# Four-layer conditioned network with gated-delta, LRU and HGRN mixers

A Trainium2 kernel in Tile, and a series of changes to it. Each change is traced through the code, then its result is given.

The kernel runs up to four layers over 512 tokens held as eight [128, 512] tiles: a mixer (`gdn`, `lru` or `hgrn`), its output projection and a gated feed-forward block. Weights stream in the order of `plan`: `load` puts a raw tile in SBUF, `fetch` splits it into an F32R high part and remainder, and `dense` sums three TensorE products per contraction tile in PSUM. ScalarE evaluates exponentials, logarithms and gates, VectorE does most elementwise work and the scans, and GpSimd takes some SBUF multiplies and the index masks. Pools with tagged slots hold the tiles. Dependencies tracked per tile order the engines, and `behind` adds scheduling edges so that a PSUM group's first matmul stays first.

## The inputs

The reference program's inputs, by name, type and shape:

~~~text
x: float32 [1, 256, 1024]
c: float32 [1, 1024]
ctx: float32 [1, 256, 1024]
c_ctx: float32 [1024]
ada_w: float32 [4, 1024, 6144]
ada_b: float32 [4, 6144]
norm_mix: float32 [4, 1024]
norm_ffn: float32 [4, 1024]
norm_final: float32 [1024]
ffn_w1: float32 [4, 1024, 2816]
ffn_w3: float32 [4, 1024, 2816]
ffn_w2: float32 [4, 2816, 1024]
gdn_w_in: float32 [2, 1024, 4128]
gdn_conv: float32 [2, 4, 3072]
gdn_a_log: float32 [2, 2, 8]
gdn_dt_bias: float32 [2, 2, 8]
gdn_norm: float32 [2, 128]
gdn_w_out: float32 [2, 1024, 1024]
lru_w_in: float32 [1, 1024, 2048]
lru_conv_w: float32 [1, 4, 1024]
lru_conv_b: float32 [1, 1024]
lru_w_r: float32 [1, 2, 8, 128, 128]
lru_b_r: float32 [1, 2, 1024]
lru_w_i: float32 [1, 2, 8, 128, 128]
lru_b_i: float32 [1, 2, 1024]
lru_lambda: float32 [1, 2, 1024]
lru_w_out: float32 [1, 1024, 1024]
hg_w_in: float32 [1, 1024, 5120]
hg_lb_logits: float32 [4, 1024]
hg_norm: float32 [1, 128]
hg_w_out: float32 [1, 1024, 1024]
~~~

## The kernel

This version passes the check below. Parts that the changes do not touch are left out, as marked.

~~~python
import numpy as np
import concourse.bass as bass
from concourse import mybir
from concourse.masks import make_identity
F32 = mybir.dt.float32
F32R = mybir.dt.float32r
BF16 = mybir.dt.bfloat16
U32 = mybir.dt.uint32
AF = mybir.ActivationFunctionType
ALU = mybir.AluOpType
PSUM = bass.MemoryType.PSUM
DRAM = bass.MemoryType.DRAM
P = 128
KT = 8
T = 512
TC = 256
DEPTH = 4
NH = 8
HB = 22
EPS = 1e-6
GRID_W = 64
ROWS = 4
GROUPS = ((0, 8), (8, 8), (16, 6))
LRU_GROUPS = ((0, 1), (2, 3), (4, 5), (6, 7))
PRM = {}
def _layout():
    at = 0
    fields = [("c", 8), ("cc", 8)]
    fields += [(f"ada{i}", 48) for i in range(DEPTH)]
# ... lines 30 to 34 left out
    for name, w in fields:
        PRM[name] = (at, w)
        at += w
    return at
NP_ = _layout()
class Net:
    def __init__(self, tc, I, out, layers=(0, 1, 2, 3), dump=None):
        self.tc, self.nc, self.I, self.out = tc, tc.nc, I, out
        self.layers, self.dump = layers, dump
        self.serial, self.ph = 0, "c"
    def nm(self, s):
        self.serial += 1
        return f"{self.ph}_{s}_{self.serial}"
    AHEAD, AHEAD_RAW = 2, 4
    def plan(self):
        out = []
        for i in self.layers:
            if i % 3 == 0:
                j = i // 3
                g = lambda nb: ("w_gin", (j, nb), 1024)
                out.append(("w_gab", (j,), 512))
                out += [g(nb) for h in range(NH) for nb in (8 + h, h)]
                out += [g({"v": 16, "z": 24}[f] + h) for part in self.gdn_fill() for f, h in part]
                out += [("w_gout", (j, n), 1024) for n in range(KT)]
            elif i % 3 == 1:
                for blks in LRU_GROUPS:
                    out += [("w_lin", (8 + b,), 1024) for b in blks] + [("w_lin", (b,), 1024) for b in blks if b < 7]
                    out.append(("w_lg", (blks[0] // 2,), 1024))
                out.append(("w_lin", (7,), 1024))
                out += [("w_lout", (0, n), 1024) for n in range(KT)]
            else:
                out += [("w_hin", (nb,), 1024) for h in range(NH) for nb in (8 + h, 16 + h, h) + ((24 + h, 25 + h) if h % 2 == 0 else ()) + (32 + h,)]
                out += [("w_hout", (0, n), 1024) for n in range(KT)]
            for k0, n in GROUPS:
                out += [("w13", (i, b), 1024) for b in range(2 * k0, 2 * (k0 + n))]
                out += [("w2", (i, m, k0), n * P) for m in range(KT)]
        return out
    def load(self, src, w, pool=None):
        t = (pool or self.p_raw).tile([P, 1024], F32, tag="raw", name=self.nm("raw"))
        self.nc.sync.dma_start(t[:, :w], src)
        return t
    def load2(self, src):
        t = (self.p_ada or self.p_raw).tile([P, 2, T], F32, tag="raw", name=self.nm("raw"))
        self.nc.sync.dma_start(t, src)
        return t
    def take(self, *key, ahead=None):
        assert self.wplan[self.wpos][0] == key[0] and self.wplan[self.wpos][1] == key[1:], (key, self.wplan[self.wpos])
        self.wpos += 1
        self.fetch(self.AHEAD if ahead is None else ahead)
        return self.wready.pop(0)
    def fetch(self, ahead=AHEAD):
        nc = self.nc
        n = len(self.wplan)
        while self.wsplit_at < min(n, self.wpos + ahead):
            while self.wload_at < min(n, self.wsplit_at + 1):
                self.wload()
            t, w = self.wraw.pop(0)
            hi = self.p_w.tile([P, 1024], F32R, tag="whi", name=self.nm("whi"))
            lo = self.p_w.tile([P, 1024], F32R, tag="wlo", name=self.nm("wlo"))
            if self.hi_dve:
                nc.vector.tensor_copy(hi[:, :w], t[:, :w])
            else:
                nc.scalar.activation(hi[:, :w], t[:, :w], AF.Copy)
            nc.vector.tensor_tensor(out=lo[:, :w], in0=t[:, :w], in1=hi[:, :w].bitcast(F32), op=ALU.subtract)
            self.wready.append((hi, lo))
            self.wsplit_at += 1
        while self.wload_at < min(n, self.wpos + self.AHEAD_RAW):
            self.wload()
# ... lines 103 to 113 left out
    def prm(self, name, a=0, b=None):
        at, w = PRM[name]
        return self.prm_t[:, at + a : at + (w if b is None else b)]
    def split(self, hi, lo, src):
        nc = self.nc
        nc.scalar.activation(hi, src, AF.Copy)
        nc.vector.tensor_tensor(out=lo, in0=src, in1=hi.bitcast(F32), op=ALU.subtract)
    def ps(self, tag):
        pool = {"d": self.p_d, "m": self.p_m, "o": self.p_o}[tag]
        return pool.tile([P, T], F32, tag=tag, name=self.nm("ps" + tag))
    def bank(self):
        self.nbank += 1
        return self.ps("ddmmmm"[self.nbank % 6])
    def dense(self, w, hs, t0=0, t1=T, ps=None):
        hi, lo = w
        if ps is None:
            ps = self.ps("d")
        n = len(hs)
        mm = self.nc.tensor.matmul
        for k, (hh, hl) in enumerate(hs):
            wh, wl = hi[:, k * P : (k + 1) * P], lo[:, k * P : (k + 1) * P]
            o = ps[:, t0:t1]
            mm(o, wh, hh[:, t0:t1], start=(k == 0), stop=False)
            mm(o, wl, hh[:, t0:t1], start=False, stop=False)
            self.pe_mark = mm(o, wh, hl[:, t0:t1], start=False, stop=(k == n - 1))
        return ps
    def dense2(self, k1, k2, hs, ps1, ps2):
        w1, w2 = self.take(*k1), self.take(*k2, ahead=1)
        for s in range(2):
            for w, ps in ((w1, ps1), (w2, ps2)):
                self.dense(w, hs, s * TC, (s + 1) * TC, ps)
        return ps1, ps2
    def gather(self, po):
        first = []
        def add(out, lhsT, rhs, stop):
            ins = self.nc.tensor.matmul(out, lhsT, rhs, start=not first, stop=stop, skip_group_check=True)
            if first:
                self.behind(ins, first[0])
            else:
                first.append(ins)
            return ins
        return add
    def tr(self, out, in_):
        k = in_.shape[0]
        self.nc.tensor.transpose(out, in_, self.ident[:k, :k])
    def sigmoid(self, out, in_):
        nc = self.nc
        nc.scalar.activation(out, in_, AF.Exp, scale=-1.0)
        nc.scalar.activation(out, out, AF.Ln, bias=1.0)
        nc.scalar.activation(out, out, AF.Exp, scale=-1.0)
    def consts(self, pool):
        nc = self.nc
        self.prm_t = pool.tile([P, NP_], F32, name="prm")
        nc.sync.dma_start(self.prm_t, self.I["prm"])
        self.sc = pool.tile([P, KT, 32], F32, name="silu_c")
        nc.vector.memset(self.sc, 0.0)
        self.log_exp()
        sg = pool.tile([P, 16], F32, name="sig_c")
# ... lines 172 to 175 left out
        self.pick = pool.tile([P, 2, 32], F32, name="pick")
# ... lines 177 to 179 left out
        self.ident = pool.tile([P, P], F32, name="ident")
        make_identity(nc, self.ident)
        self.ones = pool.tile([P, P], F32, name="ones")
        nc.vector.memset(self.ones, 1.0)
        self.eps = pool.tile([P, 1], F32, name="eps")
        nc.vector.memset(self.eps, EPS)
        self.qeps = pool.tile([P, 1], F32, name="qeps")
        nc.vector.memset(self.qeps, P * EPS * EPS)
        self.tri = []
        for d in range(2):
            self.tri.append(pool.tile([P, P], F32, name=f"tri{d}"))
            self.causal(self.tri[d], self.ones, d, P)
    def causal(self, out, in_, d, n, chunks=1, fill=0.0):
        s = 1 if d == 0 else -1
        pattern = [[s, n]] if chunks == 1 else [[0, chunks], [s, n]]
        self.nc.gpsimd.affine_select(out=out, in_=in_, pattern=pattern, compare_op=ALU.is_ge, fill=fill, base=0, channel_multiplier=-s)
    def ada(self, i, summed):
        nc = self.nc
        mod = self.p_mod.tile([P, 48, 2], F32, tag="mod", name=f"mod{i}")
        self.mod[i] = mod
        for g in range(3):
            ps = self.ps("o")
            load = lambda kt, a: self.load(self.I["ada"][i, kt * P : (kt + 1) * P, g * 2048 + a * 1024 : g * 2048 + (a + 1) * 1024], 1024, self.p_ada)
            if summed:
                acc = [[self.p_ada.tile([P, 1024], F32, tag=f"acc{a}{s}", bufs=1, name=self.nm("acc")) for s in range(2)] for a in range(2)]
# ... lines 205 to 233 left out
    def ada_out(self, i, g, ps, js):
        nc = self.nc
        sb = self.p_mod.tile([P, T], F32, tag="adasb", bufs=2, name=self.nm("adasb"))
# ... lines 237 to 252 left out
    def step_ada(self, n=1):
        for _ in range(min(n, self.ada_left)):
            next(self.ada_gen)
            self.ada_left -= 1
    def start_ada(self, i, summed):
        self.ada_gen, self.ada_left = self.ada(i, summed), 51 if summed else 54
    def stats_begin(self, pool, ahead_x=3):
        self.ahead_x = ahead_x
        self.np_ = pool
        self.acc = [pool.tile([P, TC], F32, name=self.nm("acc")) for _ in range(2)]
        self.sq = [None, None]
    def stats_add(self, n, s):
# ... lines 265 to 269 left out
        sq = self.np_.tile([P, TC], F32, tag="sq", bufs=4, name=self.nm("sq"))
# ... lines 271 to 275 left out
    def rstd(self, s):
# ... lines 277 to 280 left out
        r = self.np_.tile([P, TC], F32, tag=f"r{s}", bufs=1, name=self.nm("r"))
# ... lines 282 to 284 left out
    def behind(self, ins, first):
        self.tc.add_manual_dep(ins.ins, first.ins.name, mybir.DependencyInfo(mybir.DependencyClass.NoSync, mybir.DependencyReason.DATA), reason="order")
    def log_exp(self, last=None):
        ins = self.nc.scalar.preload_act_table_set("natural_log_exp_and_others")
        self.tc.keep_in_program_order(ins)
        if last is not None:
            self.behind(ins, last)
    def norm_mod(self, i, which, s, perm, ks=range(KT), r=None):
# ... lines 293 to 296 left out
        A = pool.tile([P, KT], F32, name=self.nm("A"))
# ... lines 298 to 305 left out
        for k in ks:
            hi, lo = self.h[k]
            bias, scale = mod[:, m0 + k, s : s + 1], A[:, k : k + 1]
            xr = pool.tile([P, TC], F32, tag="xr", bufs=self.ahead_x, name=self.nm("xr"))
            (nc.gpsimd if k % 2 else nc.vector).tensor_tensor(out=xr, in0=self.x[k][:, tok], in1=r, op=ALU.mult)
            hf = pool.tile([P, TC], F32, tag="hf", bufs=3, name=self.nm("hf"))
# ... lines 312 to 316 left out
            nc.vector.tensor_tensor(out=dst(lo[:, tok]), in0=view(hf), in1=dst(hi[:, tok].bitcast(F32)), op=ALU.subtract)
    def resid(self, ps, i, m, n, ss, perm=False, stats=False):
        nc = self.nc
        for s in ss:
# ... lines 321 to 326 left out
            if stats:
                self.stats_add(n, s)
    def last_blocks(self, key, hs, ctx, done, norm):
        for n in range(KT - 2 if ctx else KT):
            ps = self.dense(self.take(*key(n)), hs, 0 if ctx else TC, T, self.bank())
# ... lines 332 to 344 left out
    def out_proj(self, wname, j, i, hs, ctx, perm):
        self.ph = f"L{i}op"
        self.nbank = 4
        with self.tc.tile_pool(name=self.nm("norm"), bufs=1) as pool:
            self.stats_begin(pool)
            self.last_blocks(lambda n: (wname, j, n), hs, ctx,
                             lambda ps, n, ss: self.resid(ps, i, 2, n, ss, perm, True),
                             lambda s: self.norm_mod(i, "nffn", s, False))
    def ffn(self, i, ctx, after):
# ... lines 354 to 356 left out
        with self.tc.tile_pool(name=self.nm("ada"), bufs=2) as self.p_ada, self.tc.tile_pool(name=self.nm("ffn"), bufs=1) as pool:
# ... lines 358 to 360 left out
            def some_ada(slabs):
                due[0] += slabs * steps
                while due[0] >= 1:
                    due[0] -= 1
                    self.step_ada()
            def up(g):
                k0, n = GROUPS[g]
                for hb in range(k0, k0 + n):
# ... lines 369 to 374 left out
                    s = pool.tile([P, T], F32, tag="s1", bufs=2, name=self.nm("s1"))
                    self.silu_ins = nc.scalar.activation(s[:, t0:T], p1[:, t0:T], AF.Silu)
                    gf = pool.tile([P, T], F32, tag="gf", bufs=2, name=self.nm("gf"))
                    self.mark = nc.vector.tensor_tensor(out=gf[:, t0:T], in0=s[:, t0:T], in1=p3[:, t0:T], op=ALU.mult)
                    hi = pool.tile([P, T], F32R, tag="ghi", bufs=14, name=self.nm("ghi"))
                    lo = pool.tile([P, T], F32R, tag="glo", bufs=14, name=self.nm("glo"))
# ... lines 381 to 404 left out
            with self.tc.tile_pool(name=self.nm("norm"), bufs=1) as npool:
                self.stats_begin(npool)
                down(2)
    def conv(self, ps, acc, taps, bias=None, s0=0):
        nc = self.nc
        t0 = s0 * TC
        nc.scalar.activation(acc[:, t0:], ps[:, t0:], AF.Identity, scale=taps[2], bias=0.0 if bias is None else bias)
        a = acc.rearrange("p (s l) -> p s l", l=TC)[:, s0:]
        x = ps.rearrange("p (s l) -> p s l", l=TC)[:, s0:]
        for j in (1, 0, 3):
            d = j - 2
            lo, hi = max(0, -d), TC - max(0, d)
            nc.vector.scalar_tensor_tensor(out=a[:, :, lo:hi], in0=x[:, :, lo + d : hi + d], scalar=taps[j], in1=a[:, :, lo:hi], op0=ALU.mult, op1=ALU.add)
    def gdn(self, i, j, ctx, perm):
# ... lines 419 to 422 left out
        def proj(nb, a=0):
            ps = self.dense(self.take("w_gin", j, nb, ahead=0), self.h, a, T)
            due[0] += 1.5 if nb < 16 else 2
            while due[0] >= 1:
                due[0] -= 1
                self.step_ada()
            return ps
        due = [0.0]
        def taps(nb):
            at = PRM[f"conv{j}"][0]
            return [self.prm_t[:, at + 24 * tap + nb : at + 24 * tap + nb + 1] for tap in range(4)]
        def silu(p, x, a, tag="e"):
            e = p.tile([P, T], F32, tag=tag, bufs=2, name=self.nm("e"))
            self.sigmoid(e[:, a:], x[:, a:])
            nc.gpsimd.tensor_tensor(out=x[:, a:], in0=x[:, a:], in1=e[:, a:], op=ALU.mult)
            return e
        dr = {k: self.p_dram.tile(list(s), F32, tag=k, name=f"{k}{i}") for k, s in
              (("gd", (16, T)), ("pd", (16, P, T)), ("qd", (NH, P, T)), ("zd", (NH, P, T)), ("xd", (KT, P, T)))}
        if i == 0:
            dr["xd"] = [self.I["xin"][:, k, :] for k in range(KT)]
        else:
            for k in range(KT):
                nc.sync.dma_start(dr["xd"][k], self.x[k])
        vtok = self.x
        with tc.tile_pool(name=self.nm("gdn"), bufs=1) as gp:
            kT = [gp.tile([P, T], F32, name=self.nm("kT")) for _ in range(NH)]
            UN = [[gp.tile([P, 16, P], F32, tag=f"UN{grp}{d}", name=self.nm("UN")) for d in range(2)] for grp in range(2)]
            small = lambda n: gp.tile([P, 4, 16], F32, name=self.nm(n))
            g, beta, gc, egl, negegc, wk, gcb = (small(n) for n in ("g", "beta", "gc", "egl", "negegc", "wk", "gcb"))
            lnk, nk = (gp.tile([P, 4, NH], F32, name=self.nm(n)) for n in ("lnk", "nk"))
            self.ph = f"L{i}ab"
            with tc.tile_pool(name=self.nm("ab"), bufs=1) as p:
                tiny = lambda n: p.tile([P, 4, 16], F32, name=self.nm(n))
# ... lines 456 to 458 left out
                q0 = self.ps("m") if wq0 else None
                first = [(n, bank, w, self.gather(bank)) for n, bank, w in ((64, ps, wab), (P, k0, wk0), (P, q0, wq0)) if w]
                for a, b, ks in ((0, TC, range(4)), (TC, T, range(4)), (0, T, range(4, 8))) if i == 0 else ((0, TC, range(8)), (TC, T, range(8))):
                    for n, bank, w, add in first:
                        for kt in ks:
                            wh, wl = (t[:, n * kt : n * kt + n] for t in w)
# ... lines 465 to 469 left out
                ab = p.tile([64, T], F32, name=self.nm("ab"))
# ... lines 471 to 488 left out
                ea = p.tile([P, 16], F32, name=self.nm("ea"))
# ... lines 490 to 500 left out
                gT = p.tile([16, T], F32, name=self.nm("gT"))
# ... lines 502 to 512 left out
            def gbc(pool, col, tag, bufs, a=0):
                t = pool.tile([P, T], F32, tag=tag, bufs=bufs, name=self.nm("gb"))
                nc.sync.dma_start(t[:, a:], dr["gd"][col : col + 1, a:].to_broadcast([P, T - a]))
                return t
            def head_kq(p, h):
                gbs = [gbc(p, 8 * d + h, f"gb{d}", 2) for d in range(2)]
                v = lambda t: t.rearrange("p (c k) -> p c k", k=P)
                self.ph = f"L{i}kq"
                ps = k0 if h == 0 else proj(8 + h)
                self.conv(ps, kT[h], taps(8 + h))
                self.fetch()
                e = silu(p, kT[h], 0)
                nc.scalar.activation(e, kT[h], AF.Square)
                yield
                self.ph = f"L{i}kq"
                ps = q0 if h == 0 and q0 else proj(h, t0)
                q = p.tile([P, T], F32, tag="q", bufs=2, name=self.nm("q"))
                self.conv(ps, q, taps(h), s0=s0)
                self.fetch()
                silu(p, q, t0, "z")
                nc.sync.dma_start(dr["qd"][h][:, t0:], q[:, t0:])
                yield
                self.ph = f"L{i}kq"
                ss = self.ps("o")
                for c in range(4):
                    nc.tensor.matmul(ss[:, c : c + 1], e[:, c * P : (c + 1) * P], self.ones[:, 0:1], start=True, stop=True)
                nc.scalar.activation(lnk[:, :, h], ss[:, 0:4], AF.Ln, bias=self.eps)
                gk = p.tile([P, 2, 4], F32, tag="gk", bufs=2, name=self.nm("gk"))
                nc.vector.tensor_tensor(out=gk, in0=gcb.rearrange("p c (d h) -> p h d c", d=2)[:, h], in1=lnk[:, :, h].unsqueeze(1).to_broadcast([P, 2, 4]), op=ALU.add)
                yield
                self.ph = f"L{i}kq"
                kk, kq = self.ps("m"), self.ps("m")
                for c in range(4):
                    sl = slice(c * P, (c + 1) * P)
                    nc.tensor.matmul(kk[:, sl], kT[h][:, sl], kT[h][:, sl], start=True, stop=True)
                for c in range(c0, 4):
                    sl = slice(c * P, (c + 1) * P)
                    nc.tensor.matmul(kq[:, sl], kT[h][:, sl], q[:, sl], start=True, stop=True)
                for d in range(2):
                    E = gbs[d]
                    (nc.vector, nc.gpsimd)[d].tensor_tensor(out=v(E), in0=v(E), in1=gk[:, d].unsqueeze(2).to_broadcast([P, 4, P]), op=ALU.subtract)
                    self.causal(v(E), v(E), d, P, 4, -1e30)
                    nc.scalar.activation(E, E, AF.Exp)
                for d in range(2):
                    E = gbs[d]
                    pt = p.tile([P, T], F32, tag=f"pt{d}", bufs=2, name=self.nm("pt"))
# ... lines 559 to 562 left out
            def key_lengths():
                self.ph = f"L{i}kq"
                nc.scalar.activation(nk, lnk, AF.Exp, scale=0.5)
                nc.scalar.activation(lnk, lnk, AF.Exp, scale=-1.0)
                nc.vector.tensor_tensor(out=wk.rearrange("p c (d h) -> p c d h", d=2), in0=wk.rearrange("p c (d h) -> p c d h", d=2),
                                        in1=lnk.unsqueeze(2).to_broadcast([P, 4, 2, 8]), op=ALU.mult)
            def head_v(p, h):
                self.ph = f"L{i}v"
                nb = 16 + h
                ps = proj(nb)
                acc = p.tile([P, T], F32, tag="acc", bufs=2, name=self.nm("vacc"))
                self.conv(ps, acc, taps(nb))
                self.fetch()
                silu(p, acc, 0)
                tp = self.ps("m")
                for c in range(4):
                    self.tr(tp[:, c * P : (c + 1) * P], acc[:, c * P : (c + 1) * P])
                nc.scalar.copy(vtok[h], tp)
                v = vtok[h].rearrange("p (c k) -> p c k", k=P)
                nc.gpsimd.tensor_tensor(out=v, in0=v, in1=nk[:, :, h : h + 1].to_broadcast([P, 4, P]), op=ALU.mult)
            def head_z(p, h):
                self.ph = f"L{i}z"
                ps = proj(24 + h, t0)
                z = p.tile([P, T], F32, tag="e", bufs=2, name=self.nm("z"))
                self.sigmoid(z[:, t0:], ps[:, t0:])
                nc.vector.tensor_tensor(out=z[:, t0:], in0=z[:, t0:], in1=ps[:, t0:], op=ALU.mult)
                self.fetch()
                nc.sync.dma_start(dr["zd"][h][:, t0:], z[:, t0:])
            with tc.tile_pool(name=self.nm("inv"), bufs=1) as ip, tc.tile_pool(name=self.nm("work"), bufs=1) as p:
                invs = [self.inverse(ip, UN[n], f"L{i}i", self.x[6:8]) for n in range(2)]
                def solve(n, last=1):
                    for inv in invs[: last + 1]:
                        while n and next(inv, None) is not None:
                            n -= 1
                before = iter(())
                left = 17
                for h in range(NH):
                    head = head_kq(p, h)
                    for st in range(2):
                        next(head)
                        next(before, None)
                        if (h, st) >= (4, 1):
                            n = min(left, 2 if st == 0 else 1)
                            left -= n
                            solve(n, 0)
# ... lines 608 to 617 left out
                def out_split(heads):
                    for h in heads:
                        self.split(hs[h][0][:, t0:], hs[h][1][:, t0:], kT[h][:, t0:])
                products = sum(len(f) for f in fill[1:])
                done = []
                for pr in range(4):
# ... lines 624 to 634 left out
                    if pr == 1:
                        solve(1000)
                        o = [gp.tile([P, 4, T], F32R, tag=f"UN0{d}", name=self.nm("o")) for d in range(2)]
# ... lines 638 to 643 left out
    def gdn_fill(self):
        return (
            (("v", 0), ("v", 1), ("v", 2), ("z", 0)),
            (("v", 3), ("z", 1)),
            (("v", 4), ("v", 5), ("z", 2), ("z", 3)),
            (("v", 6), ("v", 7), ("z", 4), ("z", 5)),
            (("z", 6), ("z", 7)),
        )
    def inverse(self, ip, UN, ph, spare):
        nc = self.nc
        B = [slice(32 * b, 32 * b + 32) for b in range(4)]
        flat = lambda t: t.rearrange("p a b -> p (a b)")
        def t4(tag, shape=(32, 32)):
            self.ph = ph
            return ip.tile([P, *shape], F32, tag=tag, name=self.nm("i" + tag))
# ... lines 659 to 664 left out
        L = t4("b")
        nc.vector.transpose(flat(L), flat(nd))
        W = t4("a")
# ... lines 668 to 682 left out
        U = [keep[:, :, 0:16], swap[:, :, 16:32]]
# ... lines 684 to 704 left out
        X = t4("X", (16, 32))
# ... lines 706 to 730 left out
        for qt in range(2):
# ... lines 732 to 737 left out
            X = t4("X", (8, 64))
# ... lines 739 to 750 left out
    def chain(self, p, dr, gbc, heads, kT, vtok, UN, egl, negegc, wk, c0, t0, ph, j):
# ... lines 752 to 754 left out
        def load(src, tag, bufs=2):
            t = p.tile([P, T], F32, tag=tag, bufs=bufs, name=self.nm(tag))
            nc.sync.dma_start(t[:, t0:], src[:, t0:])
            return t
        pt, qt, qq, ktok, po, add = {}, {}, {}, {}, {}, {}
        for h in heads:
# ... lines 761 to 772 left out
            ktok[h] = p.tile([P, T], F32, tag="ktok", bufs=2, name=self.nm("ktok"))
# ... lines 774 to 781 left out
        S = {}
        tile = lambda tag, h, d: p.tile([P, P], F32, tag=f"{tag}{h % 2}{d}", name=self.nm(tag))
# ... lines 784 to 836 left out
    def head_norm(self, p, po, z, w, t0, out, qq=None):
        nc = self.nc
        sq = p.tile([P, T], F32, tag="osq", name=self.nm("osq"))
        nc.scalar.activation(sq[:, t0:T], po[:, t0:T], AF.Square)
        if qq is not None:
            nc.vector.tensor_tensor(out=sq[:, t0:T], in0=sq[:, t0:T], in1=qq[:, t0:T], op=ALU.add)
        ps = self.ps("m")
        nc.tensor.matmul(ps[:, t0:T], self.ones, sq[:, t0:T], start=True, stop=True)
        nc.scalar.activation(sq[:, t0:T], ps[:, t0:T], AF.Ln, bias=self.eps if qq is None else self.qeps, scale=1.0 / P)
        nc.scalar.activation(sq[:, t0:T], sq[:, t0:T], AF.Exp, scale=-0.5)
        nc.vector.tensor_tensor(out=sq[:, t0:T], in0=po[:, t0:T], in1=sq[:, t0:T], op=ALU.mult)
        nc.vector.scalar_tensor_tensor(out=out[:, t0:T], in0=sq[:, t0:T], scalar=w, in1=z[:, t0:T], op0=ALU.mult, op1=ALU.mult)
    def lru(self, i, perm):
        nc, tc = self.nc, self.tc
        self.ph = f"L{i}m"
        with tc.tile_pool(name=self.nm("lruh"), bufs=1) as hp:
            hs = [(hp.tile([P, T], F32R, name=self.nm("lhi")), hp.tile([P, T], F32R, name=self.nm("llo"))) for _ in range(KT)]
            with tc.tile_pool(name=self.nm("lru"), bufs=1) as p:
                sp, e, u, neg, pos = (p.tile([P, 16], F32, name=f"lam{k}") for k in range(5))
# ... lines 856 to 866 left out
                t2 = lambda tag, bufs, dt=F32: p.tile([P, T], dt, tag=tag, bufs=bufs, name=self.nm(tag))
# ... lines 868 to 872 left out
    def lru_blocks(self, i, t2, neg, pos, hs):
# ... lines 874 to 876 left out
        def x_products(blks):
            if blks[0] == 0:
                ps = self.dense2(("w_lin", 8), ("w_lin", 9), self.h, self.ps("d"), self.ps("d"))
            else:
                ps = [self.dense(self.take("w_lin", 8 + b), self.h) for b in blks]
            px.update(zip(blks, ps))
        def conv(b):
            xc[b] = t2("xc", 4)
            self.conv(px[b], xc[b], [self.prm("lcw", 8 * tap + b, 8 * tap + b + 1) for tap in range(4)], self.prm("lcb", b, b + 1))
            xs[b] = t2("xhi", 3, F32R), t2("xlo", 3, F32R)
            nc.vector.tensor_copy(xs[b][0], xc[b])
            nc.gpsimd.tensor_tensor(out=xs[b][1], in0=xc[b], in1=xs[b][0].bitcast(F32), op=ALU.subtract)
        def gate_products(blks):
            for b in blks:
                if b == 7:
                    continue
                pg[b] = self.dense(self.take("w_lin", b), self.h, ps=self.ps("o"))
        def gelu(b):
            gate[b] = t2("gate", 4)
            nc.scalar.activation(gate[b], pg[b], AF.Gelu_apprx_tanh)
        def root(b, d):
            nc.scalar.activation(tt[b, d], tt[b, d], AF.Ln)
            nc.scalar.activation(tt[b, d], tt[b, d], AF.Exp, scale=0.5)
        x_products(LRU_GROUPS[0])
        for b in LRU_GROUPS[0]:
            conv(b)
        gate_products(LRU_GROUPS[0])
        for n, blks in enumerate(LRU_GROUPS):
            after = LRU_GROUPS[n + 1] if n + 1 < len(LRU_GROUPS) else ()
            bd = [(b, d) for b in blks for d in range(2)]
            for b in blks:
# ... lines 908 to 910 left out
            for b, d in bd:
                for which, store, bias in ((0, rr, "lbr"), (1, ii, "lbi")):
                    ps = self.ps("m")
                    at = 4 * (b % 2) + 2 * d + which
                    self.dense([w[:, at * P : (at + 1) * P] for w in wg], [xs[b]], ps=ps)
                    store[b, d] = t2(f"g{which}", 6)
                    nc.scalar.activation(store[b, d], ps, AF.Sigmoid, bias=self.prm(bias, 8 * d + b, 8 * d + b + 1))
                nc.gpsimd.tensor_tensor(out=ii[b, d], in0=ii[b, d], in1=xc[b], op=ALU.mult)
            for b, d in bd:
                tt[b, d] = t2("t", 6)
                nc.scalar.activation(tt[b, d], rr[b, d], AF.Tanh, scale=pos[:, 8 * d + b : 8 * d + b + 1])
            if after:
                x_products(after)
            else:
                pg[7] = self.dense(self.take("w_lin", 7), self.h, ps=self.ps("o"))
            nc.scalar.preload_act_table_set("natural_log_exp_and_others")
            for b, d in bd:
                a = rr[b, d]
                nc.scalar.activation(a, a, AF.Exp, scale=neg[:, 8 * d + b : 8 * d + b + 1])
                a2 = t2("a2", 2)
                if after:
                    nc.scalar.activation(a2, a, AF.Square)
                else:
                    nc.vector.tensor_tensor(out=a2, in0=a, in1=a, op=ALU.mult)
                nc.vector.scalar_tensor_tensor(out=tt[b, d], in0=a2, scalar=1.0, in1=tt[b, d], op0=ALU.add, op1=ALU.mult)
            for k, b in enumerate(blks):
                for d in range(2):
                    root(b, d)
                if k < len(after):
                    conv(after[k])
            gate_products(after)
            if not after:
                gelu(7)
                nc.scalar.preload_act_table_set("natural_log_exp_and_others")
            for b in blks:
                hd = []
                for d in range(2):
                    a, bb = rr[b, d], ii[b, d]
                    (nc.gpsimd if not after and d == 1 else nc.vector).tensor_tensor(out=bb, in0=bb, in1=tt[b, d], op=ALU.mult)
                    hh = tt[b, d]
                    if d == 0:
                        nc.vector.tensor_tensor_scan(out=hh, data0=a, data1=bb, initial=0.0, op0=ALU.mult, op1=ALU.add)
                    else:
                        f = lambda t, s: t[:, s * TC : (s + 1) * TC][:, ::-1]
                        nc.vector.tensor_tensor_scan(out=f(hh, 0), data0=f(a, 0), data1=f(bb, 0), initial=0.0, op0=ALU.mult, op1=ALU.add)
                        nc.vector.tensor_tensor_scan(out=f(hh, 1), data0=f(a, 1), data1=f(bb, 1), initial=hh[:, 0:1], op0=ALU.mult, op1=ALU.add)
                    hd.append(hh)
                (nc.gpsimd if after else nc.vector).tensor_tensor(out=hd[0], in0=hd[0], in1=hd[1], op=ALU.add)
                nc.vector.tensor_tensor(out=hd[0], in0=hd[0], in1=gate[b], op=ALU.mult)
                if after:
                    nc.vector.tensor_copy(hs[b][0], hd[0])
                else:
                    nc.scalar.copy(hs[b][0], hd[0])
                nc.vector.tensor_tensor(out=hs[b][1], in0=hd[0], in1=hs[b][0].bitcast(F32), op=ALU.subtract)
    def hgrn(self, i, perm):
        nc, tc = self.nc, self.tc
        self.ph = f"L{i}m"
        CH = 64
        mm = nc.tensor.matmul
        with tc.tile_pool(name=self.nm("hgh"), bufs=1) as hp:
            hs = [(hp.tile([P, T], F32R, name=self.nm("hhi")), hp.tile([P, T], F32R, name=self.nm("hlo"))) for _ in range(KT)]
            with tc.tile_pool(name=self.nm("hg"), bufs=1) as gp, tc.tile_pool(name=self.nm("hgt"), bufs=2) as p:
                lg = self.prm("lbl").rearrange("p (l b) -> p l b", l=4)
                mx, sm, lb, om, no = (gp.tile([P, 8], F32, name=f"hl{k}") for k in range(5))
                ex = gp.tile([P, 4, 8], F32, name="hex")
                nc.vector.tensor_tensor(out=mx, in0=lg[:, 0], in1=lg[:, 1], op=ALU.max)
                nc.vector.tensor_tensor(out=mx, in0=mx, in1=lg[:, 2], op=ALU.max)
                nc.vector.tensor_tensor(out=mx, in0=mx, in1=lg[:, 3], op=ALU.max)
                nc.vector.tensor_tensor(out=ex, in0=lg, in1=mx.unsqueeze(1).to_broadcast([P, 4, 8]), op=ALU.subtract)
                nc.scalar.activation(ex, ex, AF.Exp)
                nc.vector.tensor_tensor(out=lb, in0=ex[:, 1], in1=ex[:, 2], op=ALU.add)
                nc.vector.tensor_tensor(out=sm, in0=ex[:, 0], in1=lb, op=ALU.add)
# ... lines 983 to 988 left out
                for d in range(2):
                    t = gp.tile([P, T], F32, name=f"rm{d}")
# ... lines 991 to 993 left out
                    m = gp.tile([P, CH], F32, name=f"hm{d}")
# ... lines 995 to 998 left out
                AT = [[gp.tile([P, 4, P], F32, name=f"AT{d}{b}") for b in range(2)] for d in range(2)]
# ... lines 1000 to 1003 left out
                t2 = lambda tag, bufs=2: p.tile([P, T], F32, tag=tag, bufs=bufs, name=self.nm(tag))
                halves = [slice(0, 64), slice(64, 128)]
                def proj(nb):
                    return self.dense(self.take("w_hin", nb), self.h)
                def values(h):
# ... lines 1009 to 1019 left out
                    v = p.tile([P, 4, 256], F32, tag="vtok", name=self.nm("vtok"))
                    for b in range(2):
                        nc.scalar.copy(v[:, 2 * b : 2 * b + 2, :].rearrange("p c k -> p (c k)"), ps[b])
                    return v
                for h in range(NH):
# ... lines 1025 to 1028 left out
                    for d in range(2):
                        ps = pf[d] if h == 0 else proj(8 + 8 * d + h)
                        sig.append(t2(f"sig{d}"))
                        self.sigmoid(sig[d], ps)
                    ps = proj(h)
# ... lines 1034 to 1036 left out
                    if h % 2 == 0:
                        vpair = values(h)
                    vtok = vpair[:, :, P * (h % 2) : P * (h % 2) + P]
                    ps = proj(32 + h)
                    z = t2("z")
                    self.sigmoid(z, ps)
                    nc.vector.tensor_tensor(out=z, in0=z, in1=ps, op=ALU.mult)
                    po = self.ps("o")
                    add, across = self.gather(po), []
                    for d in range(2):
                        s = sig[d]
                        gcum, lf = t2("gcum"), t2("lf", 1)
                        nc.scalar.activation(lf, s, AF.Ln, scale=omh, bias=lbh)
                        nc.vector.tensor_scalar(out=s, in0=s, scalar1=noh, scalar2=omh, op0=ALU.mult, op1=ALU.add)
                        rev = (lambda t: t) if d == 0 else (lambda t: t[:, ::-1])
                        nc.vector.tensor_tensor_scan(out=rev(gcum), data0=rev(rm[d]), data1=rev(lf), initial=0.0, op0=ALU.mult, op1=ALU.add)
                        gv = v3(gcum)
                        mid, end = (CH // 2, CH - 1) if d == 0 else (CH - 1 - CH // 2, 0)
                        first, step = min(mid, end), abs(end - mid)
                        bcl = lambda t, at: t[:, :, at : at + 1].to_broadcast([P, 8, CH])
                        qe, ke, qd, kt = t2("qe"), t2("ke"), t2("qdd"), t2("ktt")
                        nc.vector.tensor_tensor(out=v3(lf), in0=gv, in1=bcl(gv, mid), op=ALU.subtract)
                        dec = p.tile([P, 8, 2], F32, tag=f"dec{d}", name=self.nm("dec"))
                        nc.scalar.activation(dec, gv[:, :, first : first + step + 1 : step], AF.Exp)
                        at_mid, at_end = (0, 1) if d == 0 else (1, 0)
                        nc.scalar.activation(gcum, lf, AF.Exp)
                        nc.scalar.activation(ke, lf, AF.Exp, scale=-1.0)
                        nc.vector.tensor_tensor(out=qe, in0=gcum, in1=q, op=ALU.mult)
                        nc.vector.tensor_tensor(out=ke, in0=ke, in1=s, op=ALU.mult)
                        nc.vector.tensor_tensor(out=v3(kt), in0=v3(ke), in1=bcl(gv, end), op=ALU.mult)
                        nc.gpsimd.tensor_tensor(out=v3(qd), in0=v3(qe), in1=bcl(dec, at_mid), op=ALU.mult)
                        sc = self.ps("m")
                        for c in range(8):
                            cl = slice(CH * c, CH * c + CH)
                            mm(sc[halves[c % 2], (c // 2) * CH : (c // 2 + 1) * CH], ke[:, cl], qe[:, cl], start=True, stop=True, tile_position=(0, 64 * (c % 2)))
                        at = AT[d][h % 2]
                        scv = sc[:, :256].rearrange("p (c l) -> p c l", l=CH)
                        for q_ in halves:
                            nc.vector.copy_predicated(at[q_, :, q_], mask[d][q_].unsqueeze(1).to_broadcast([64, 4, CH]), scv[q_])
                        tp = self.ps("m")
                        for c in range(4):
                            self.tr(tp[:, c * P : (c + 1) * P], kt[:, c * P : (c + 1) * P])
                        ktok = p.tile([P, 4, P], F32, tag="ktok", name=self.nm("ktok"))
                        nc.scalar.copy(ktok.rearrange("p c k -> p (c k)"), tp)
                        if d == 1:
                            both = p.tile([P, 4, P], F32, tag="both", bufs=1, name=self.nm("both"))
                            nc.gpsimd.tensor_tensor(out=both, in0=AT[0][h % 2], in1=at, op=ALU.add)
                        seq = list(range(8)) if d == 0 else [3, 2, 1, 0, 7, 6, 5, 4]
                        S, ups = None, {}
                        up = [self.ps("m"), self.ps("m")]
                        for c in sorted(range(8), key=lambda c: (seq.index(c) // 2, c % 2)):
                            if c != seq[-1]:
                                half, to = c % 2, slice((c // 2) * P, (c // 2 + 1) * P)
                                q_ = halves[half]
                                mm(up[half][:, to], ktok[q_, c // 2, :], vtok[q_, c // 2, :], start=True, stop=True, tile_position=(64 * half, 0))
                                ups[c] = up[half][:, to]
                        for c in seq:
                            cl = slice(CH * c, CH * c + CH)
                            if S is not None:
                                across.append((po[:, cl], S, qd[:, cl]))
                            if c == seq[-1]:
                                break
                            new = p.tile([P, P], F32, tag=f"S{d}", bufs=7, name=self.nm("S"))
                            if S is None:
                                nc.vector.tensor_copy(new, ups[c])
                            else:
                                nc.vector.scalar_tensor_tensor(out=new, in0=S, scalar=dec[:, c, at_end : at_end + 1], in1=ups[c], op0=ALU.mult, op1=ALU.add)
                            S = new
                    for out, S, qd in reversed(across):
                        add(out, S, qd, False)
                    for c in range(4):
                        add(po[:, c * P : (c + 1) * P], vtok[:, c, :], both[:, c, :], c == 3)
                    self.head_norm(p, po, z, self.prm("hnorm"), 0, z)
                    self.split(hs[h][0], hs[h][1], z)
            self.out_proj("w_hout", 0, i, hs, True, perm)
    def final(self):
        nc = self.nc
        self.ph = "fin"
        r = self.rstd(1)
        for k in range(KT):
            o = self.np_.tile([P, TC], F32, tag="xr", bufs=3, name=self.nm("o"))
            nc.vector.scalar_tensor_tensor(out=o, in0=self.x[k][:, TC:T], scalar=self.prm("nfin", k, k + 1), in1=r, op0=ALU.mult, op1=ALU.mult)
            nc.sync.dma_start(self.out[:, k, :], o)
    def mix_norm(self, i, s, *part):
        self.ph = f"L{i}n"
        self.norm_mod(i, "nmix", s, i % 2 == 1, *part)
    def run(self):
        nc, tc = self.nc, self.tc
        with (
            tc.tile_pool(name="const", bufs=1) as pc,
            tc.tile_pool(name="xh", bufs=1) as px,
            tc.tile_pool(name="raw", bufs=4) as self.p_raw,
            tc.tile_pool(name="w", bufs=3) as self.p_w,
            tc.tile_pool(name="mod", bufs=2) as self.p_mod,
            tc.tile_pool(name="dram", bufs=1, space=DRAM) as self.p_dram,
            tc.tile_pool(name="psd", bufs=2, space=PSUM) as self.p_d,
            tc.tile_pool(name="psm", bufs=4, space=PSUM) as self.p_m,
            tc.tile_pool(name="pso", bufs=2, space=PSUM) as self.p_o,
        ):
# ... lines 1136 to 1138 left out
            self.x = [px.tile([P, T], F32, name=f"x{k}") for k in range(KT)]
            self.h = [(px.tile([P, T], F32R, name=f"hhi{k}"), px.tile([P, T], F32R, name=f"hlo{k}")) for k in range(KT)]
# ... lines 1141 to 1144 left out
            with tc.tile_pool(name="norm0", bufs=1) as pool, tc.tile_pool(name="ada0", bufs=8) as self.p_ada:
# ... lines 1146 to 1157 left out
            for n, i in enumerate(self.layers):
# ... lines 1159 to 1169 left out
                if n + 1 < len(self.layers):
                    self.start_ada(self.layers[n + 1], True)
                def after(s):
                    if self.dump is not None and s == 1:
                        for k in range(KT):
                            nc.sync.dma_start(self.dump[i][:, k, :], self.x[k])
                    if n + 1 < len(self.layers):
                        self.mix_norm(self.layers[n + 1], s)
                    elif s == 1:
                        self.final()
                self.ffn(i, ctx, after)
def _cols(v):
    return np.asarray(v).reshape(-1, P).T
def _blocks(w):
    w = np.asarray(w)
    k, n = w.shape
    return np.ascontiguousarray(w.reshape(k // P, P, n // P, P).transpose(2, 1, 0, 3).reshape(n // P, P, k))
# ... lines 1187 to 1189 left out
    def put(name, v):
        at, w = PRM[name]
        assert v.shape[1] == w, name
        prm[:, at : at + w] = v
# ... lines 1194 to 1239 left out
def kernel(**inputs):
# ... lines 1241 to 1245 left out
    ins = {k: nc.dram_tensor(f"in_{k}", v.shape, F32, kind="ExternalInput").ap() for k, v in arrays.items()}
    out = nc.dram_tensor("out_0", (P, KT, TC), F32, kind="ExternalOutput").ap()
# ... lines 1248 to 1253 left out
~~~

## The check

Each version is built for the chip and then run in the instruction-level simulator with its race detector on. The run must end, and the outputs must be finite and agree with the reference within bounds. A version can fail by a data race (a PSUM bank conflict among them), a semaphore race, a deadlock, NaN or inf, wrong values, a read of memory that it has not written, or a refusal by the build. The simulator fills memory that was never written with NaN and refuses most reads of bytes that still belong to an earlier tile. Tile gives a tile its slot at its first write; tiles of one tag take their slots in the order in which the code first writes them, while other ready work may be reordered; a deadlock over slots is found when the kernel is built.

## Change 1, to the kernel above

~~~diff
--- before.py
+++ after.py
@@ -538,7 +538,7 @@
                     nc.tensor.matmul(ss[:, c : c + 1], e[:, c * P : (c + 1) * P], self.ones[:, 0:1], start=True, stop=True)
                 nc.scalar.activation(lnk[:, :, h], ss[:, 0:4], AF.Ln, bias=self.eps)
                 gk = p.tile([P, 2, 4], F32, tag="gk", bufs=2, name=self.nm("gk"))
-                nc.vector.tensor_tensor(out=gk, in0=gcb.rearrange("p c (d h) -> p h d c", d=2)[:, h], in1=lnk[:, :, h].unsqueeze(1).to_broadcast([P, 2, 4]), op=ALU.add)
+                nc.vector.scalar_tensor_tensor(out=gk, in0=gcb.rearrange("p c (d h) -> p h d c", d=2)[:, h], scalar=-1.0, in1=lnk[:, :, h].unsqueeze(1).to_broadcast([P, 2, 4]), op0=ALU.mult, op1=ALU.subtract)
                 yield
                 self.ph = f"L{i}kq"
                 kk, kq = self.ps("m"), self.ps("m")
@@ -550,9 +550,9 @@
                     nc.tensor.matmul(kq[:, sl], kT[h][:, sl], q[:, sl], start=True, stop=True)
                 for d in range(2):
                     E = gbs[d]
-                    (nc.vector, nc.gpsimd)[d].tensor_tensor(out=v(E), in0=v(E), in1=gk[:, d].unsqueeze(2).to_broadcast([P, 4, P]), op=ALU.subtract)
                     self.causal(v(E), v(E), d, P, 4, -1e30)
-                    nc.scalar.activation(E, E, AF.Exp)
+                    for c in range(4):
+                        nc.scalar.activation(v(E)[:, c], v(E)[:, c], AF.Exp, bias=gk[:, d, c : c + 1])
                 for d in range(2):
                     E = gbs[d]
                     pt = p.tile([P, T], F32, tag=f"pt{d}", bufs=2, name=self.nm("pt"))
@@ -577,9 +577,9 @@
                 tp = self.ps("m")
                 for c in range(4):
                     self.tr(tp[:, c * P : (c + 1) * P], acc[:, c * P : (c + 1) * P])
-                nc.scalar.copy(vtok[h], tp)
-                v = vtok[h].rearrange("p (c k) -> p c k", k=P)
-                nc.gpsimd.tensor_tensor(out=v, in0=v, in1=nk[:, :, h : h + 1].to_broadcast([P, 4, P]), op=ALU.mult)
+                for c in range(4):
+                    sl = slice(c * P, (c + 1) * P)
+                    nc.scalar.activation(vtok[h][:, sl], tp[:, sl], AF.Copy, scale=nk[:, c, h : h + 1])
             def head_z(p, h):
                 self.ph = f"L{i}z"
                 ps = proj(24 + h, t0)
@@ -1042,7 +1042,7 @@
                     self.sigmoid(z, ps)
                     nc.vector.tensor_tensor(out=z, in0=z, in1=ps, op=ALU.mult)
                     po = self.ps("o")
-                    add, across = self.gather(po), []
+                    add = self.gather(po)
                     for d in range(2):
                         s = sig[d]
                         gcum, lf = t2("gcum"), t2("lf", 1)
@@ -1052,19 +1052,18 @@
                         nc.vector.tensor_tensor_scan(out=rev(gcum), data0=rev(rm[d]), data1=rev(lf), initial=0.0, op0=ALU.mult, op1=ALU.add)
                         gv = v3(gcum)
                         mid, end = (CH // 2, CH - 1) if d == 0 else (CH - 1 - CH // 2, 0)
-                        first, step = min(mid, end), abs(end - mid)
-                        bcl = lambda t, at: t[:, :, at : at + 1].to_broadcast([P, 8, CH])
+                        bcl = lambda at: gv[:, :, at : at + 1].to_broadcast([P, 8, CH])
                         qe, ke, qd, kt = t2("qe"), t2("ke"), t2("qdd"), t2("ktt")
-                        nc.vector.tensor_tensor(out=v3(lf), in0=gv, in1=bcl(gv, mid), op=ALU.subtract)
-                        dec = p.tile([P, 8, 2], F32, tag=f"dec{d}", name=self.nm("dec"))
-                        nc.scalar.activation(dec, gv[:, :, first : first + step + 1 : step], AF.Exp)
-                        at_mid, at_end = (0, 1) if d == 0 else (1, 0)
-                        nc.scalar.activation(gcum, lf, AF.Exp)
+                        nc.vector.tensor_tensor(out=v3(lf), in0=gv, in1=bcl(mid), op=ALU.subtract)
+                        nc.vector.tensor_tensor(out=v3(kt), in0=bcl(end), in1=gv, op=ALU.subtract)
+                        nc.scalar.activation(qe, lf, AF.Exp)
                         nc.scalar.activation(ke, lf, AF.Exp, scale=-1.0)
-                        nc.vector.tensor_tensor(out=qe, in0=gcum, in1=q, op=ALU.mult)
+                        nc.scalar.activation(kt, kt, AF.Exp)
+                        nc.scalar.activation(gcum, gcum, AF.Exp)
+                        nc.vector.tensor_tensor(out=qe, in0=qe, in1=q, op=ALU.mult)
                         nc.vector.tensor_tensor(out=ke, in0=ke, in1=s, op=ALU.mult)
-                        nc.vector.tensor_tensor(out=v3(kt), in0=v3(ke), in1=bcl(gv, end), op=ALU.mult)
-                        nc.gpsimd.tensor_tensor(out=v3(qd), in0=v3(qe), in1=bcl(dec, at_mid), op=ALU.mult)
+                        nc.gpsimd.tensor_tensor(out=kt, in0=kt, in1=s, op=ALU.mult)
+                        nc.gpsimd.tensor_tensor(out=qd, in0=gcum, in1=q, op=ALU.mult)
                         sc = self.ps("m")
                         for c in range(8):
                             cl = slice(CH * c, CH * c + CH)
@@ -1093,19 +1092,16 @@
                         for c in seq:
                             cl = slice(CH * c, CH * c + CH)
                             if S is not None:
-                                across.append((po[:, cl], S, qd[:, cl]))
+                                add(po[:, cl], S, qd[:, cl], d == 1)
                             if c == seq[-1]:
                                 break
-                            new = p.tile([P, P], F32, tag=f"S{d}", bufs=7, name=self.nm("S"))
+                            new = p.tile([P, P], F32, tag=f"S{d}", bufs=3, name=self.nm("S"))
                             if S is None:
                                 nc.vector.tensor_copy(new, ups[c])
                             else:
-                                nc.vector.scalar_tensor_tensor(out=new, in0=S, scalar=dec[:, c, at_end : at_end + 1], in1=ups[c], op0=ALU.mult, op1=ALU.add)
+                                at_ = CH * c + end
+                                nc.vector.scalar_tensor_tensor(out=new, in0=S, scalar=gcum[:, at_ : at_ + 1], in1=ups[c], op0=ALU.mult, op1=ALU.add)
                             S = new
-                    for out, S, qd in reversed(across):
-                        add(out, S, qd, False)
-                    for c in range(4):
-                        add(po[:, c * P : (c + 1) * P], vtok[:, c, :], both[:, c, :], c == 3)
                     self.head_norm(p, po, z, self.prm("hnorm"), 0, z)
                     self.split(hs[h][0], hs[h][1], z)
             self.out_proj("w_hout", 0, i, hs, True, perm)
~~~

The change moves a bias and a scale in `gdn` into ScalarE activations, recomputes the `hgrn` decays by exponentiating `gcum` in place, and rewrites how `po` is accumulated. Two things are to be checked: whether `po` receives every product that `head_norm` needs, across chunks and within them, and whether `gcum` keeps its logarithms until `lf` and `kt` have been formed from them.

`gather(po)` is made once per head, so only the first `add` starts the group. In the loop over `seq`, `S is None` at the first chunk, so each direction issues seven products `add(po[:, cl], S, qd[:, cl], d == 1)`. That is 14 in all, each bringing a state from other chunks. Scores inside a chunk take another path: `copy_predicated` writes them into `at`, and GpSimd sums `AT[0][h % 2]` and `at` into `both`. The deleted loop held the four matmuls of `vtok[:, c, :]` with `both[:, c, :]`. From the line that forms `both` down to `head_norm`, nothing now reads it, so `po` lacks every product within a chunk.

`lf` and `kt` are VectorE subtractions that read `gv`, a view of `gcum`. The in-place `nc.scalar.activation(gcum, gcum, AF.Exp)` follows both and is held by their tracked reads, so the logarithms survive long enough. That place holds, but `head_norm` squares and normalises a `po` with four of its 18 products missing, for every head, and wrong values go on through `w_hout`.

Verdict: it gives wrong values.

Result: the version gave wrong values.

~~~text
output 0 (1, 256, 1024): relative error 7.236e-01 (under 2e-2 is asked for); farthest at (0, 219, 978): -3.317514181137085 for 3.2775979042053223
~~~

## Change 2, to the kernel above

~~~diff
--- before.py
+++ after.py
@@ -431,10 +431,10 @@
         def taps(nb):
             at = PRM[f"conv{j}"][0]
             return [self.prm_t[:, at + 24 * tap + nb : at + 24 * tap + nb + 1] for tap in range(4)]
-        def silu(p, x, a, tag="e"):
+        def silu(p, x, a, tag="e", on=nc.gpsimd):
             e = p.tile([P, T], F32, tag=tag, bufs=2, name=self.nm("e"))
             self.sigmoid(e[:, a:], x[:, a:])
-            nc.gpsimd.tensor_tensor(out=x[:, a:], in0=x[:, a:], in1=e[:, a:], op=ALU.mult)
+            on.tensor_tensor(out=x[:, a:], in0=x[:, a:], in1=e[:, a:], op=ALU.mult)
             return e
         dr = {k: self.p_dram.tile(list(s), F32, tag=k, name=f"{k}{i}") for k, s in
               (("gd", (16, T)), ("pd", (16, P, T)), ("qd", (NH, P, T)), ("zd", (NH, P, T)), ("xd", (KT, P, T)))}
@@ -538,7 +538,7 @@
                     nc.tensor.matmul(ss[:, c : c + 1], e[:, c * P : (c + 1) * P], self.ones[:, 0:1], start=True, stop=True)
                 nc.scalar.activation(lnk[:, :, h], ss[:, 0:4], AF.Ln, bias=self.eps)
                 gk = p.tile([P, 2, 4], F32, tag="gk", bufs=2, name=self.nm("gk"))
-                nc.vector.tensor_tensor(out=gk, in0=gcb.rearrange("p c (d h) -> p h d c", d=2)[:, h], in1=lnk[:, :, h].unsqueeze(1).to_broadcast([P, 2, 4]), op=ALU.add)
+                nc.vector.scalar_tensor_tensor(out=gk, in0=gcb.rearrange("p c (d h) -> p h d c", d=2)[:, h], scalar=-1.0, in1=lnk[:, :, h].unsqueeze(1).to_broadcast([P, 2, 4]), op0=ALU.mult, op1=ALU.subtract)
                 yield
                 self.ph = f"L{i}kq"
                 kk, kq = self.ps("m"), self.ps("m")
@@ -550,9 +550,9 @@
                     nc.tensor.matmul(kq[:, sl], kT[h][:, sl], q[:, sl], start=True, stop=True)
                 for d in range(2):
                     E = gbs[d]
-                    (nc.vector, nc.gpsimd)[d].tensor_tensor(out=v(E), in0=v(E), in1=gk[:, d].unsqueeze(2).to_broadcast([P, 4, P]), op=ALU.subtract)
                     self.causal(v(E), v(E), d, P, 4, -1e30)
-                    nc.scalar.activation(E, E, AF.Exp)
+                    for c in range(4):
+                        nc.scalar.activation(v(E)[:, c], v(E)[:, c], AF.Exp, bias=gk[:, d, c : c + 1])
                 for d in range(2):
                     E = gbs[d]
                     pt = p.tile([P, T], F32, tag=f"pt{d}", bufs=2, name=self.nm("pt"))
@@ -573,7 +573,7 @@
                 acc = p.tile([P, T], F32, tag="acc", bufs=2, name=self.nm("vacc"))
                 self.conv(ps, acc, taps(nb))
                 self.fetch()
-                silu(p, acc, 0)
+                silu(p, acc, 0, on=nc.vector)
                 tp = self.ps("m")
                 for c in range(4):
                     self.tr(tp[:, c * P : (c + 1) * P], acc[:, c * P : (c + 1) * P])
~~~

The change negates `gk` and adds it as the per-chunk bias of the `Exp` after masking, and moves the `silu` product of `head_v` to VectorE. Two things are to be checked: whether the masked bias form gives `E` the values that the earlier subtraction gave, and whether each `gk[:, d, c : c + 1]` is the per-partition operand belonging to chunk `c`.

`gbc` fills `E` with one row of `dr["gd"]`, broadcast over the partitions. `gk` is now `gcb` times -1.0 minus `lnk`, the exact negative of the earlier sum, and the activation forms `Exp(E + gk)`. At a kept entry that is the exponent the subtraction gave. At an excluded entry `causal` has already written `-1e30`. Float32 neighbours there lie about 7.6e22 apart, so the bias is lost in rounding and `Exp` returns zero, as it did for the filled entries earlier.

`gcb.rearrange("p c (d h) -> p h d c", d=2)[:, h]` is indexed by d, then c. `lnk[:, :, h]` has c as its free axis and is repeated over d. Column c of `lnk` comes from `ss[:, c : c + 1]`, the matmul of chunk c of `e` with `ones`, so partition p is token p of that chunk. `gk[:, d, c : c + 1]` is therefore [P, 1] and meets `v(E)[:, c]`, the same chunk. The moved `silu` multiply has `acc` and `e` in SBUF, and `self.tr` still reads `acc` behind it.

Verdict: it passes the check.

Result: the version passed the check.

## Change 3, on top of change 2

~~~diff
--- before.py
+++ after.py
@@ -577,9 +577,9 @@
                 tp = self.ps("m")
                 for c in range(4):
                     self.tr(tp[:, c * P : (c + 1) * P], acc[:, c * P : (c + 1) * P])
-                nc.scalar.copy(vtok[h], tp)
-                v = vtok[h].rearrange("p (c k) -> p c k", k=P)
-                nc.gpsimd.tensor_tensor(out=v, in0=v, in1=nk[:, :, h : h + 1].to_broadcast([P, 4, P]), op=ALU.mult)
+                for c in range(4):
+                    sl = slice(c * P, (c + 1) * P)
+                    nc.scalar.activation(vtok[h][:, sl], tp[:, sl], AF.Copy, scale=nk[:, c, h : h + 1])
             def head_z(p, h):
                 self.ph = f"L{i}z"
                 ps = proj(24 + h, t0)
~~~

The change replaces the copy of `tp` into `vtok[h]` and the GpSimd multiply by `nk` with four ScalarE copies that scale by `nk`. Two things are to be checked: whether `AF.Copy` applies the per-partition scale `nk[:, c, h : h + 1]` to the matching chunk of `tp`, and whether `nk` holds its final values before the first of these copies runs.

`self.tr` writes the transpose of chunk c of `acc` into `tp[:, c * P : (c + 1) * P]`, with tokens on partitions. The removed multiply viewed `vtok[h]` as `p (c k)` and multiplied chunk c by `nk[:, c, h]` repeated over k. Each new copy reads `tp[:, sl]` for the same c, writes `vtok[h][:, sl]`, and takes `nk[:, c, h : h + 1]`, a [128, 1] operand. The Trainium skill, "ScalarE: Activation LUTs", states that an activation computes func(scale * in + bias) and accepts a per-partition scale. With Copy as the function, the result is `tp * nk`, the product formed before. The four slices cover all 512 columns of `vtok[h]`.

`nk` is written by `key_lengths`, as `Exp` of half of `lnk`. In the version it starts from, `nc.gpsimd.tensor_tensor` in `head_v` read `nk` directly after `nc.scalar.copy(vtok[h], tp)`, with no write of `nk` between. The new reads stand at that same point of the program, so the same write precedes them, and the tracked read-after-write dependency orders them behind it.

Verdict: it passes the check.

Result: the version passed the check.

## Change 4, to the kernel above

~~~diff
--- before.py
+++ after.py
@@ -1093,10 +1093,10 @@
                         for c in seq:
                             cl = slice(CH * c, CH * c + CH)
                             if S is not None:
-                                across.append((po[:, cl], S, qd[:, cl]))
+                                add(po[:, cl], S, qd[:, cl], d == 1)
                             if c == seq[-1]:
                                 break
-                            new = p.tile([P, P], F32, tag=f"S{d}", bufs=7, name=self.nm("S"))
+                            new = p.tile([P, P], F32, tag=f"S{d}", bufs=3, name=self.nm("S"))
                             if S is None:
                                 nc.vector.tensor_copy(new, ups[c])
                             else:
~~~

The change issues each cross-chunk product into `po` inside the state loop instead of collecting it in `across`, and cuts the `S` tiles to three buffers. Two things are to be checked: whether three slots per `S` tag suffice for every reader of a state to finish before its slot is needed, and whether `po` accumulates correctly with the new first matmul and `stop` flags.

Each direction creates seven states under tag `S{d}`. State j has at most two readers: the `add` at the next chunk, and, unless j is the last, the `scalar_tensor_tensor` that forms state j + 1. Both are traced before state j + 3, the one that needs its slot among three. The `add` reads `S`, `qd` and `po`, and the update reads `dec` and `ups`, all formed without any later state. Nothing holds a state to the end of the head any more, since `across` stays empty, so each slot is released before its next use without a circle.

`po` gets its start flag from the first `add`, now chunk 1 of d = 0, and `behind` keeps the others after it. The Trainium skill, "PSUM — Partial Sum Buffer", says that such a matmul clears the bits of the whole bank, that later matmuls overwrite where a bit is clear and add where it is set, and that the last flag has no effect. Fourteen cross-chunk products and four `both` products, covering all 512 columns, therefore sum in `po`. The early `d == 1` stop flags change nothing, and `head_norm` reads after all 18.

Verdict: it passes the check.

Result: the version passed the check.

## Change 5, on top of change 4

~~~diff
--- before.py
+++ after.py
@@ -915,7 +915,7 @@
                     self.dense([w[:, at * P : (at + 1) * P] for w in wg], [xs[b]], ps=ps)
                     store[b, d] = t2(f"g{which}", 6)
                     nc.scalar.activation(store[b, d], ps, AF.Sigmoid, bias=self.prm(bias, 8 * d + b, 8 * d + b + 1))
-                nc.gpsimd.tensor_tensor(out=ii[b, d], in0=ii[b, d], in1=xc[b], op=ALU.mult)
+                nc.vector.tensor_tensor(out=ii[b, d], in0=ii[b, d], in1=xc[b], op=ALU.mult)
             for b, d in bd:
                 tt[b, d] = t2("t", 6)
                 nc.scalar.activation(tt[b, d], rr[b, d], AF.Tanh, scale=pos[:, 8 * d + b : 8 * d + b + 1])
@@ -1042,7 +1042,7 @@
                     self.sigmoid(z, ps)
                     nc.vector.tensor_tensor(out=z, in0=z, in1=ps, op=ALU.mult)
                     po = self.ps("o")
-                    add, across = self.gather(po), []
+                    add = self.gather(po)
                     for d in range(2):
                         s = sig[d]
                         gcum, lf = t2("gcum"), t2("lf", 1)
@@ -1052,19 +1052,18 @@
                         nc.vector.tensor_tensor_scan(out=rev(gcum), data0=rev(rm[d]), data1=rev(lf), initial=0.0, op0=ALU.mult, op1=ALU.add)
                         gv = v3(gcum)
                         mid, end = (CH // 2, CH - 1) if d == 0 else (CH - 1 - CH // 2, 0)
-                        first, step = min(mid, end), abs(end - mid)
-                        bcl = lambda t, at: t[:, :, at : at + 1].to_broadcast([P, 8, CH])
+                        bcl = lambda at: gv[:, :, at : at + 1].to_broadcast([P, 8, CH])
                         qe, ke, qd, kt = t2("qe"), t2("ke"), t2("qdd"), t2("ktt")
-                        nc.vector.tensor_tensor(out=v3(lf), in0=gv, in1=bcl(gv, mid), op=ALU.subtract)
-                        dec = p.tile([P, 8, 2], F32, tag=f"dec{d}", name=self.nm("dec"))
-                        nc.scalar.activation(dec, gv[:, :, first : first + step + 1 : step], AF.Exp)
-                        at_mid, at_end = (0, 1) if d == 0 else (1, 0)
-                        nc.scalar.activation(gcum, lf, AF.Exp)
+                        nc.vector.tensor_tensor(out=v3(lf), in0=gv, in1=bcl(mid), op=ALU.subtract)
+                        nc.vector.tensor_tensor(out=v3(kt), in0=bcl(end), in1=gv, op=ALU.subtract)
+                        nc.scalar.activation(qe, lf, AF.Exp)
                         nc.scalar.activation(ke, lf, AF.Exp, scale=-1.0)
-                        nc.vector.tensor_tensor(out=qe, in0=gcum, in1=q, op=ALU.mult)
+                        nc.scalar.activation(kt, kt, AF.Exp)
+                        nc.scalar.activation(gcum, gcum, AF.Exp)
+                        nc.vector.tensor_tensor(out=qe, in0=qe, in1=q, op=ALU.mult)
                         nc.vector.tensor_tensor(out=ke, in0=ke, in1=s, op=ALU.mult)
-                        nc.vector.tensor_tensor(out=v3(kt), in0=v3(ke), in1=bcl(gv, end), op=ALU.mult)
-                        nc.gpsimd.tensor_tensor(out=v3(qd), in0=v3(qe), in1=bcl(dec, at_mid), op=ALU.mult)
+                        nc.gpsimd.tensor_tensor(out=kt, in0=kt, in1=s, op=ALU.mult)
+                        nc.gpsimd.tensor_tensor(out=qd, in0=gcum, in1=q, op=ALU.mult)
                         sc = self.ps("m")
                         for c in range(8):
                             cl = slice(CH * c, CH * c + CH)
@@ -1079,17 +1078,20 @@
                         ktok = p.tile([P, 4, P], F32, tag="ktok", name=self.nm("ktok"))
                         nc.scalar.copy(ktok.rearrange("p c k -> p (c k)"), tp)
                         if d == 1:
-                            both = p.tile([P, 4, P], F32, tag="both", bufs=1, name=self.nm("both"))
+                            both = p.tile([P, 4, P], F32, tag="both", name=self.nm("both"))
                             nc.gpsimd.tensor_tensor(out=both, in0=AT[0][h % 2], in1=at, op=ALU.add)
+                            for c in range(4):
+                                add(po[:, c * P : (c + 1) * P], vtok[:, c, :], both[:, c, :], False)
                         seq = list(range(8)) if d == 0 else [3, 2, 1, 0, 7, 6, 5, 4]
                         S, ups = None, {}
-                        up = [self.ps("m"), self.ps("m")]
-                        for c in sorted(range(8), key=lambda c: (seq.index(c) // 2, c % 2)):
-                            if c != seq[-1]:
-                                half, to = c % 2, slice((c // 2) * P, (c // 2 + 1) * P)
-                                q_ = halves[half]
-                                mm(up[half][:, to], ktok[q_, c // 2, :], vtok[q_, c // 2, :], start=True, stop=True, tile_position=(64 * half, 0))
-                                ups[c] = up[half][:, to]
+                        for half in range(2):
+                            up = self.ps("m")
+                            q_ = halves[half]
+                            for c in range(half, 8, 2):
+                                if c != seq[-1]:
+                                    to = slice((c // 2) * P, (c // 2 + 1) * P)
+                                    mm(up[:, to], ktok[q_, c // 2, :], vtok[q_, c // 2, :], start=True, stop=True, tile_position=(64 * half, 0))
+                                    ups[c] = up[:, to]
                         for c in seq:
                             cl = slice(CH * c, CH * c + CH)
                             if S is not None:
@@ -1100,12 +1102,9 @@
                             if S is None:
                                 nc.vector.tensor_copy(new, ups[c])
                             else:
-                                nc.vector.scalar_tensor_tensor(out=new, in0=S, scalar=dec[:, c, at_end : at_end + 1], in1=ups[c], op0=ALU.mult, op1=ALU.add)
+                                at_ = CH * c + end
+                                nc.vector.scalar_tensor_tensor(out=new, in0=S, scalar=gcum[:, at_ : at_ + 1], in1=ups[c], op0=ALU.mult, op1=ALU.add)
                             S = new
-                    for out, S, qd in reversed(across):
-                        add(out, S, qd, False)
-                    for c in range(4):
-                        add(po[:, c * P : (c + 1) * P], vtok[:, c, :], both[:, c, :], c == 3)
                     self.head_norm(p, po, z, self.prm("hnorm"), 0, z)
                     self.split(hs[h][0], hs[h][1], z)
             self.out_proj("w_hout", 0, i, hs, True, perm)
~~~

The change recomputes the `hgrn` decays from `gcum` exponentiated in place, adds the `both` products before the second direction's loop, allocates `up` per half, and moves one `lru` multiply to VectorE. Two things are to be checked: whether `gcum` holds logarithms or exponentials as each of its readers requires, and whether `po` receives every product once before `head_norm` reads it.

`lf` is `gv` minus its middle and `kt` is the chunk's end value minus `gv`, both taken by VectorE while `gcum` holds logarithms. `nc.scalar.activation(gcum, gcum, AF.Exp)` comes after both and is held by their reads. The two later readers want exponentials: `qd` becomes exp(g) times `q`, and the state update takes `gcum[:, at_ : at_ + 1]` at `CH * c + end`, the value `dec[:, c, at_end]` had. The earlier `kt`, with factors exp(mid - g) and exp(end - mid), equals exp(end - g) times `s`, which is the new form.

`po` receives seven `add` calls from d = 0, then four `both` products, then seven from d = 1: 18, each once. The first carries the start flag, `behind` keeps the rest after it, and `head_norm` follows them all. The per-half `up` tiles run the same seven products per direction in two `m` banks. `both` gains one 2 KiB slot, while the `S` tags hold 6 slots of 512 bytes, 3 KiB, against 14 slots, 7 KiB, in the kernel above, so the pool stays smaller than there. The `lru` multiply reads SBUF tiles from `t2`, which VectorE reaches.

Verdict: it passes the check.

Result: the version passed the check.
